# A change to a kernel

A Trainium2 kernel in raw Bass. Each change is traced through the code before it is run; then its result is given, and at the end why.

## The inputs

From the reference program:

~~~python
D_MODEL = 1024
BATCH = 1
SEQ = 512
DEPTH = 1
CHUNK = 64
MEM_LEN = 256
Q_BLOCK = 128
EPS = 1e-6
RET_HEADS = 4
RET_DK = D_MODEL // RET_HEADS
RET_DV = 2 * RET_DK
RET_THETA_BASE = 10000.0
DIFF_HEADS = 8
DIFF_DK = D_MODEL // (2 * DIFF_HEADS)
DIFF_DV = 2 * DIFF_DK
ROPE_THETA = 500000.0
ROT_DIM = DIFF_DK // 4
LAMBDA_INIT_SCALE = 0.1
MEM_HEADS = 4
MEM_DH = D_MODEL // MEM_HEADS
D_FF = 2816
N_BRANCHES = 3
RET_QK_W = RET_HEADS * RET_DK
RET_V_W = RET_HEADS * RET_DV
DIFF_QK_W = DIFF_HEADS * 2 * DIFF_DK
DIFF_V_W = DIFF_HEADS * DIFF_DV
MEM_Q_W = MEM_HEADS * MEM_DH
GATE_W = N_BRANCHES * D_MODEL
IN_SPLITS = (RET_QK_W, RET_QK_W, RET_V_W, RET_V_W, DIFF_QK_W, DIFF_QK_W, DIFF_V_W, MEM_Q_W, GATE_W)
D_IN = int(sum(IN_SPLITS))
IN_OFFSETS = tuple(int(o) for o in np.cumsum(IN_SPLITS)[:-1])
DEPTH_2 = 2
A_HEADS = 4
A_DK = 128
A_DV = 128
CONV_K = 4
B_HEADS = 4
B_DK = 128
B_DV = 128
C_HEADS = 16
C_KV_HEADS = 4
C_GROUP = C_HEADS // C_KV_HEADS
C_HD = 64
def setup_inputs(seed=0):
    out = dict(first_inputs(seed))
    for name, value in second_inputs(seed + 1).items():
        if name != "x":
            out[name + "_2"] = value
    return out
def setup_inputs(seed=0):
    import zlib
    import numpy as np
    out = dict(_drawn_inputs(seed))
    spreads = {}
    factors = {'b_gate': 8.0,
     'mem_norm': 8.0,
     'mem_q_norm': 8.0,
     'mem_k_norm': 8.0,
     'i_bias_b_2': 200.0,
     'diff_q_norm': 7.387,
     'diff_k_norm': 8.0,
     'diff_lambda_q1': 6.206,
     'diff_lambda_k1': 8.0,
     'diff_lambda_q2': 6.114,
     'diff_lambda_k2': 8.0,
     'diff_subln': 6.778,
     'ffn2_norm': 7.231,
     'sinks_c_2': 2.765}
    for name, (base, spread) in spreads.items():
        noise = np.random.default_rng([zlib.crc32(name.encode()), seed]).standard_normal(out[name].shape)
        drawn = base * np.exp(spread * noise) if base else spread * noise
        out[name] = __import__('jax').numpy.asarray(drawn.astype(out[name].dtype))
    for name, factor in factors.items():
        out[name] = (out[name] * factor).astype(out[name].dtype)
    return out
~~~

## The kernel

This version passes the check below. Parts that the changes do not touch are left out, as marked.

~~~python
from contextlib import ExitStack
import math
import numpy as np
import concourse.bass as bass
from concourse import mybir
F32 = mybir.dt.float32
F32R = mybir.dt.float32r
I32 = mybir.dt.int32
ALU = mybir.AluOpType
ACT = mybir.ActivationFunctionType
AX = mybir.AxisListType.X
T = 512
D = 1024
EPS = 1e-6
PT = 4
RR = 4
RS = 6
# ... lines 18 to 25 left out
def constants():
# ... lines 27 to 51 left out
    dm = np.zeros((128, 4, 4, 128), np.float32)
# ... lines 53 to 112 left out
VOFF = {}
NVEC = 0
for _k, _n, _ in VEC:
    VOFF[_k] = NVEC
    NVEC += _n
KNOWN = {}
class Marks:
    def __init__(self, ctx, nc, known):
        self.ctx, self.nc, self.known = ctx, nc, known
        self.sems, self.count, self.value, self.step = {}, {}, {}, 0
    def sem(self, part):
        if part not in self.sems:
            self.sems[part] = self.ctx.enter_context(self.nc.semaphore(part))
        return self.sems[part]
    def up(self, engine, name, *i, by=1):
        part = engine + "_" + name.partition("_")[0]
        self.count[part] = self.count.get(part, 0) + by
        assert (name, *i) not in self.value, (name, *i)
        self.value[name, *i] = part, self.count[part], self.step
        return self.sem(part), by
    def at(self, name, *i):
        if not self.known:
            return self.sem("any"), 1
        part, count, _ = self.known[name, *i]
        return self.sem(part), count
# ... lines 138 to 142 left out
WG, WU, WD = ("ffn1_w_gate", "ffn2_w_gate"), ("ffn1_w_up", "ffn2_w_up"), ("ffn1_w_down", "ffn2_w_down")
O_RQ, O_RK, O_RV, O_RG, O_DQ, O_DK, O_DV, O_MQ, O_G = 0, 1024, 2048, 4096, 6144, 7168, 8192, 9216, 10240
BOFF = 2056
MQS = (0, 1, 4, 2, 3, 5, 6, 7)
# ... lines 147 to 163 stand in the diff
    for h in range(4):
        if h == 0:
            p += [("r_open", k) for k in range(8)] + [("fac", "nmix"), ("r_lin", 0, 3), ("bc", "nmix"), ("r_tab",)]
# ... lines 167 to 181 left out
def plan_diff():
    wide = [x for m in range(8) for x in (("g", 0, m), ("r_out", 3, m))] + [("g", 1, m) for m in range(8)] + [("mq", m) for m in range(3)]
# ... lines 184 to 187 left out
        before = f[:2] if f[0][0] == "r_out" else f[:1]
# ... lines 189 to 221 left out
def plan_ab():
# ... lines 223 to 227 left out
    wide = {}
    def pair(a, b, fills, xs):
# ... lines 230 to 245 left out
    def ml(h, first=True):
# ... lines 247 to 276 left out
def plan_swa():
    p = [("so", k) for k in range(8)] + [("fac", "nc1"), ("sl", 1), ("bc", "nc1"), ("sq", 8), ("sq", 9), ("sq", 0), ("sq", 1)]
    p += [("sv", k) for k in range(8)] + [("sr", 8), ("sr", 9), ("sr", 0), ("sr", 1), ("ss", 0), ("ss", 1)]
    def step(n):
# ... lines 281 to 332 left out
STEPS = split(plan())
def between(a, b):
    return STEPS[STEPS.index(a):STEPS.index(b)] if b else STEPS[STEPS.index(a):]
ORDER = [
# ... lines 337 to 362 left out
    [
# ... lines 364 to 366 left out
        ("mx", 0, 1), ("mkn", 3), ("ms", 0, 2), ("mx", 0, 2), ("ms", 0, 3), ("mx", 0, 3), ("mt", 0, 0), ("ms", 1, 0), ("mx", 1, 0), ("mt", 0, 1),
        ("ms", 1, 1), ("mx", 1, 1), ("mt", 0, 2), ("ms", 1, 2), ("mt", 0, 3), ("g", 2, 0), ("mx", 1, 2), ("mo", 0), ("ms", 1, 3), ("mx", 1, 3),
        ("ms", 2, 0), ("mx", 2, 0), ("mt", 1, 0), ("mt", 1, 1), ("ms", 2, 1), ("mx", 2, 1), ("mt", 1, 2), ("ms", 2, 2), ("mx", 2, 2), ("mt", 1, 3),
        ("g", 2, 1), ("mo", 1), ("mt", 2, 0), ("ms", 2, 3), ("mx", 2, 3), ("ms", 3, 0), ("mt", 2, 1), ("mt", 2, 2), ("ms", 3, 1), ("mx", 3, 0),
        ("mx", 3, 1), ("ms", 3, 2), ("ms", 3, 3), ("mt", 2, 3), ("mx", 3, 2), ("mx", 3, 3), ("g", 2, 2),
# ... lines 372 to 378 stand in the diff
        ("m_v", 0, 3), ("m_v", 0, 4), ("m_v", 0, 5), ("m_v", 0, 1), ("c", 0, 2), ("fk", 0), ("m_v", 0, 2), ("gv", 1), ("m_v", 0, 6), ("fq", 0),
        ("m_v", 0, 7), ("c", 1, 1), ("gs",), ("n", 0), ("c", 1, 0), ("m_q", 0), ("dec", 0), ("fk", 1), ("kk", 0), ("LT", 0), ("c", 1, 2), ("fq", 1),
# ... lines 381 to 440 left out
PLAN = (between(STEPS[0], ("d_v", 0))
# ... lines 442 to 490 left out
def turns(engine):
    place = {s: n + LATE[engine][s] + math.copysign(0.5, LATE[engine][s]) if s in LATE[engine] else n for n, s in enumerate(PLAN)}
    return sorted((p, min(n, math.floor(p)), s) for n, (s, p) in enumerate(place.items()))
MUL, ADD, SUB, MAX, MIN, POW = ALU.mult, ALU.add, ALU.subtract, ALU.max, ALU.min, ALU.pow
# ... lines 495 to 498 left out
def program(nc, x_in, mem_in, p_in, pos1, pos2, lam_in, vec_in, cst_in, dm_in, wst, out, total, dry=False):
    blocks = []
    with ExitStack() as ctx:
        sb = lambda n, s, d=F32: ctx.enter_context(nc.sbuf_tensor(n, s, d))
        PS = ctx.enter_context(nc.psum_tensor("PS", [128, 8, 512], F32))
# ... lines 504 to 511 stand in the diff
        TAB = sb("TAB", [128, 4, T])
        VC = sb("VC", [128, NVEC])
# ... lines 514 to 516 left out
        RBT = sb("RBT", [128, T + 256])
        RB, RBM = RBT[:, 0:T], RBT[:, T:T + 256]
# ... lines 519 to 521 left out
        marks = Marks(ctx, nc, {} if dry else KNOWN)
        at = marks.at
# ... lines 524 to 526 left out
        vcol = lambda k, i=0: VC[:, VOFF[k] + i:VOFF[k] + i + 1]
# ... lines 528 to 530 left out
        as4 = lambda ap: ap.rearrange("p (a c) -> p a c", c=128)
        f32 = lambda ap: ap.bitcast(F32)
        x, acc, ar, tmp, tab = [(lambda i, a=a: a[:, i, :]) for a in (X, ACC, AR, TMP, TAB)]
        DM = AR[:, 16:20, :].rearrange("p a t -> p (a t)")
        memv = AR[:, 16:20, :].rearrange("p a t -> p (a t)").rearrange("p (k t) -> p k t", k=8)
        mkv = AR[:, 8:12, :].rearrange("p a t -> p (a t)").rearrange("p (k t) -> p k t", k=8)
        mem_p = lambda i: AR[:, 18 + i // 2, 256 * (i % 2):256 * (i % 2) + 256]
# ... lines 538 to 543 stand in the diff
        lv_x, lv_u = [(lambda h, n=n: half(slot(h, "X"), n)) for n in range(2)]
        lv_t = lambda h: half(slot(h, "T"), 0)
        p_sum = lambda h: ar((18, 19, 5, 14)[h])
        convs = [tuple(s[1:]) for s in PLAN if s[0] == "c"]
# ... lines 548 to 557 left out
        NORM = {"n1": ("a", 1 / D, 8, 4, 1, 1.0), "nmix": ("b", 1 / D, 8, 4, 1, 1.0), "nmem": ("c", 1 / D, 8, 2, 1, 1.0),
# ... lines 559 to 573 left out
        def nw(n):
            st, _, _, nt, ncol, _ = NORM[n]
# ... lines 576 to 594 left out
        def added(l, m):
            return ("x_ple", 1, m) if l else ("lo", "nc1", m)
        def sq(n, k):
            if n == "n1":
                return ar(k)
# ... lines 600 to 606 stand in the diff
            given[i] = turn[0]
            before, last_out[i], bank_of[label] = last_out[i], label, i
            return [before] if before else []
        def psum(*label):
            return PS[:, bank_of[label], :]
        def tensor(e):
            def up(name, *i):
                return marks.up("pe", name, *i)
            def bank(*label):
                for mark in lend(label):
                    e.wait_ge(*at(*mark))
# ... lines 618 to 640 stand in the diff
                hh, ll = (HH, HL) if opd == "H" else (AH, AL)
                for j, k in enumerate(ks):
                    w = block(name, l, rowlist[j] if rowlist else [(rows + 128 * j, 1, 128)], cols)
                    hi, lo = need(k) if need else (None, None)
                    if hi:
                        e.wait_ge(*at(*hi))
                    z = mm3(o, w, hh[:, k, 0:n], ll[:, k, 0:n], j == 0, j == len(ks) - 1, lo)
                z.then_inc(*up("mm", *done))
            def row_of(outs, k, first, last, tiles, opd, need=None, done=None, rowlist=None):
                hh, ll = (HH, HL) if opd == "H" else (AH, AL)
                for j, (o, (name, l, cols)) in enumerate(zip(outs, tiles)):
                    w = block(name, l, rowlist[k] if rowlist else [(128 * k, 1, 128)], cols)
                    hi, lo = need if need and j == 0 else (None, None)
                    if hi:
                        e.wait_ge(*at(*hi))
                    z = mm3(o, w, hh[:, k, :], ll[:, k, :], first, last, lo)
                if done:
                    z.then_inc(*up("mm", *done))
# ... lines 659 to 674 stand in the diff
                if done:
                    z.then_inc(*up("mm", *done))
            def columns(o, col, q, ind, first, nt=4):
# ... lines 678 to 693 left out
            cc = lambda c0, n=128: [(c0, 1, n)]
            opened = {}
            sel = lambda h: CST[0:4, C_ID + h:C_ID + h + 1].to_broadcast([4, 128])
            e.wait_ge(*at("warm"))
            for _ in range(WARM):
# ... lines 699 to 705 stand in the diff
                    o = bank("var", n)
                    e.wait_ge(*at("gathered_fin" if n in ("nfin", "n1") else "gathered", n, last(n)))
                    if last(n) == K - 1:
                        across(o, sq(n, 0)).then_inc(*up("mm", "fac", n))
                    else:
                        columns(o, 0, sq(n, 0), one1, True, NORM[n][3])
                        e.wait_ge(*at("square", n, K - 1))
                        columns(o, 0, sq(n, K - 1), one1, False, NORM[n][3]).then_inc(*up("mm", "fac", n))
                elif kind == "bc":
                    spread(i[0], ("rb", i[0]), ("bc", i[0]))
                elif kind == "f_open":
                    f, k = i
                    n = ("n1", "nff")[f]
                    if k == 0:
                        opened[kind] = [bank(w, f, m) for m in (0, 1) for w in ("gate", "up")]
                    tiles = [(w[f], 0, cc(128 * m)) for m in (0, 1) for w in (WG, WU)]
                    row_of(opened[kind], k, k == 0, k == 7, tiles, "H", (("hi", n, k), ("lo", n, k)), ("f_open", f) if k == 7 else None)
                elif kind == "f_extra":
# ... lines 724 to 733 stand in the diff
                    lin(("down", f, gi, m), ("x_ffn", f, gi, m), WD[f], 0, cc(128 * m), [4 * (gi % 2) + j for j in range(len(g))], "A",
                        (lambda k: (("act_hi", f, g[k % 4]), ("act_lo", f, g[k % 4]))) if m == 0 else None, rows=128 * g[0])
                elif kind == "r_open":
# ... lines 737 to 739 left out
                    tiles = [("w_in", 0, [(O_RQ, 2, 128)]), ("w_in", 0, [(O_RQ + 1, 2, 128)]), ("w_in", 0, [(O_RK, 2, 128)])]
# ... lines 741 to 807 left out
                elif kind == "d_sc":
                    h, q = i
                    nk = 128 * (q + 1)
                    for r in range(2):
                        o, lo = bank("d_exp", h, q, r), 64 * r
# ... lines 813 to 904 left out
                elif kind == "ab_open":
# ... lines 906 to 908 left out
                    tiles = [("w_in_ab_2", 0, cc(512 * j)) for j in range(3)]
# ... lines 910 to 982 left out
                elif kind == "l":
                    h, lv, part = i
                    c, T_, U_, X_ = lv_c(h), lv_t(h), lv_u(h), lv_x(h)
                    L, U = as4(slot(h, "L")), as4(slot(h, "U"))
                    lo, hi = slice(0, 64), slice(64, 128)
# ... lines 988 to 1034 left out
                elif kind == "s":
                    h, t, part = i
# ... lines 1037 to 1174 left out
                elif kind == "ss":
                    u, ip = i[0] // 2, i[0] % 2
                    kt = ar(8 + u // 4)
                    for f in range(2):
                        o, lo = bank(*(("s_sink", i[0]) if f else ("s_scaled", i[0], 0))), 64 * f
# ... lines 1180 to 1210 left out
        s_v = AR[:, 10:12, :].rearrange("p a t -> p (a t)").rearrange("p (t c) -> p t c", t=4)
        s_p = lambda n: (AR[:, 12 + 2 * (n % 4):14 + 2 * (n % 4), :] if n % 4 < 2 else ACC[:, 2 * (n % 4) - 4:2 * (n % 4) - 2, :]).rearrange(
# ... lines 1213 to 1218 stand in the diff
            def tt(o, a, b, op):
                return e.tensor_tensor(o, a, b, op)
            def ts(o, a, s1, s2, op0, op1=None):
                return e.tensor_scalar(o, a, s1, s2, op0, op1) if op1 is not None else e.tensor_scalar(o, a, s1, None, op0)
            def stt(o, a, s, b, op0, op1):
                return e.scalar_tensor_tensor(out=o, in0=a, scalar=s, in1=b, op0=op0, op1=op1)
            def sums(n):
                _, _, _, nt, nc_, _ = NORM[n]
                return psum("var", n)[:, 0:64 * nt].rearrange("p (t c) -> p t c", t=nt)[:, :, 0:nc_]
            def summed(n):
                e.wait_ge(*at("mm", "fac", n))
# ... lines 1230 to 1232 left out
            def d_added(h, j):
                o = psum(*(("d_added", h, 1) if j else ("d_wide", h))).rearrange("p (t g c) -> p t g c", t=4, g=2)
                e.wait_ge(*(at("mm", "fac", ("nd", h)) if j else at("mm", "d_across", h)))
                e.reduce_sum(nsum(("nd", h))[:, :, 2 * j:2 * j + 2], o, AX).then_inc(*up("d_added", h, j))
            def variance(n, done=None):
# ... lines 1238 to 1240 left out
                if n[0] == "nd":
# ... lines 1242 to 1245 left out
                    stt(nwt(n, 0)[:, :, 0:2], nsum(n)[:, :, 0:2], 64.0 * mult, eps_mix[:, :, 0:2], MUL, ADD).then_inc(*up("var", n))
                elif n[0] == "nq":
                    ts(nq_eps(n[1]), summed(n), 128.0 * EPS * mult, 128.0 * EPS * EPS, MUL, ADD).then_inc(*up("var", n))
                elif n[0] in ("nr", "nk") or last(n) == NORM[n][2] - 1:
                    ts(nwt(n, 0), summed(n), mult, EPS, MUL, ADD).then_inc(*up("var", n))
                elif n == "nqm":
                    e.wait_ge(*at("mm", *done))
                    ts(nwt(n, 0), sums(n), 256.0 * mult, 256.0 * EPS, MUL, ADD).then_inc(*up("var", n))
                else:
                    e.wait_ge(*at("mm", *(done or ("fac", n))))
                    ts(nwt(n, 0), sums(n), mult, EPS, MUL, ADD).then_inc(*up("var", n))
            def scaled_variance(n, eps):
# ... lines 1258 to 1260 left out
                stt(nwt(n, 0), summed(n), NORM[n][1] / post ** 2, eps, MUL, ADD).then_inc(*up("var", n))
            def low(n, k, src, w):
                e.wait_ge(*at("hi", n, k))
                stt(HL[:, k, :], src, w, f32(HH[:, k, :]), MUL, SUB).then_inc(*up("lo", n, k))
            def gather(n, k):
                e.wait_ge(*at("square", n, k))
                if k > 1:
                    e.wait_ge(*at("gathered_fin", n, k - 1))
                tt(sq(n, 0), sq(n, 0), sq(n, k), ADD).then_inc(*up("gathered_fin", n, k))
# ... lines 1270 to 1273 left out
            bc4 = lambda k: VC[:, VOFF[k]:VOFF[k] + 4].unsqueeze(1).to_broadcast([128, 4, 4])
            v4 = lambda i: SC[:, i, :].rearrange("p (t h) -> p t h", t=4)
            z2 = lambda i: Z[:, i, :].rearrange("p (a t h) -> p a t h", a=2, t=4)
            of_head = lambda i, h: v4(i)[:, :, h:h + 1].to_broadcast([128, 4, 128])
# ... lines 1278 to 1286 stand in the diff
                        e.wait_ge(*at("nfin_eps"))
                        scaled_variance(n, nwt("na", 2))
                    else:
                        variance(n)
                    if n == "nfin":
                        e.wait_ge(*at("var", n))
                        ts(nwt("na", 2), nwt(n, 0), EPS, None, MUL).then_inc(*up("nfin_eps"))
                elif kind == "bc":
                    n = i[0]
                    e.wait_ge(*at("mm", "bc", n))
                    if n == "nmem":
                        e.tensor_copy(RBM, psum("rb", n)[:, 0:256]).then_inc(*up("rb", n))
                    elif n not in ("nab", "ns0", "nco", "ns1"):
                        e.tensor_copy(RB, psum("rb", n)).then_inc(*up("rb", n))
                    if n not in ("nab", "ns0", "nco", "ns1"):
                        e.wait_ge(*at("rb", n))
                elif kind == "f_open":
                    f, k = i
                    if f == 0:
                        if k == 4:
                            e.wait_ge(*at("cst"))
# ... lines 1308 to 1322 stand in the diff
                elif kind == "f_down":
                    f, gi, m = i
                    e.wait_ge(*at("mm", "down", f, gi, m))
                    if gi:
                        e.wait_ge(*at("x_ffn", f, gi - 1, m))
                    stt(x(m), psum("x_ffn", f, gi, m), 0.5, x(m), MUL, ADD).then_inc(*up("x_ffn", f, gi, m))
                    if gi == 5 and f == 0:
                        e.wait_ge(*at("x_ffn", f, gi, m))
                        low("nmix", m, x(m), vcol("mix", m))
                    elif gi == 5:
                        if 0 < m <= last("nfin"):
                            gather("nfin", m)
                        e.wait_ge(*at("x_ffn", f, gi, m))
                        low("na", m, x(m), small("d", "fg", 8)[:, m:m + 1])
                elif kind == "tab":
# ... lines 1338 to 1345 left out
                    if j < 2 - f:
# ... lines 1347 to 1349 left out
                        ts(ar(2), ar(1), CST[:, inv:inv + 1], None, MUL).then_inc(*up("angle", f, j, 1))
                        e.wait_ge(*at("angle", f, j, 1))
                        ts(ar(3), ar(2), 1.0 / (2 * math.pi), MAGIC, MUL, ADD).then_inc(*up("angle", f, j, 2))
# ... lines 1353 to 1685 left out
                elif kind == "LT":
                    h = i[0]
                    L, o, lo, hi = as4(slot(h, "L")), as4(psum("LT", h)), slice(0, 64), slice(64, 128)
# ... lines 1689 to 1713 left out
                elif kind == "l":
                    h, lv, part = i
                    c, T_, U_, U = lv_c(h), lv_t(h), lv_u(h), as4(slot(h, "U"))
                    lo, hi = slice(0, 64), slice(64, 128)
# ... lines 1718 to 1753 left out
                elif kind == "s":
                    h, t, part = i
# ... lines 1756 to 1916 left out
                elif kind == "ss":
# ... lines 1918 to 1941 left out
                    ts(st[:, 2, :], top, -1.0, None, MUL).then_inc(*up("s_neg", n))
                    tt(s4(3), sk, t4, SUB).then_inc(*up("s_sink", n))
# ... lines 1944 to 1956 left out
                elif kind == "sc":
# ... lines 1958 to 1968 stand in the diff
            def act(o, a, f, bias=None, scale=1.0, accum=None):
                kw = {"scale": scale}
                if bias is not None:
                    kw["bias"] = bias
                if accum is not None:
                    kw["accum_out"] = accum
                return e.activation(o, a, f, **kw)
            def square(n, k, src, scale=1.0):
                nt = NORM[n][3]
                if k > 2 and n != "n1":
                    e.wait_ge(*at("gathered_fin" if n == "nfin" else "gathered", n, k - 2))
                act(sq(n, k)[:, 0:128 * nt], src, ACT.Square, scale=scale).then_inc(*up("square", n, k))
            def high(n, k, src, w):
                act(HH[:, k, :], src, ACT.Copy, scale=w).then_inc(*up("hi", n, k))
            gains = lambda i: vcol("gains", i)
            panels = 0
            e.wait_ge(*at("vec"))
            for marks.step, s, (kind, *i) in turns("scalar"):
                if kind == "f_open" and i[0] == 0:
                    k = i[1]
                    e.wait_ge(*at(f"x{k}"))
                    high("n1", k, x(k), vcol("ffn1", k))
# ... lines 1991 to 2002 stand in the diff
                    e.wait_ge(*at("act", f, m))
                    if j == 0 and gi > 1:
                        e.wait_ge(*at("mm", "down", f, gi - 2, 7))
                    elif j == 0 and f:
                        e.wait_ge(*at("mm", "wo", 7))
                    act(AH[:, 4 * (gi % 2) + j, :], tmp(2 + m % 2), ACT.Copy).then_inc(*up("act_hi", f, m))
                elif kind == "f_down" and i[1] == 5:
# ... lines 2010 to 2016 stand in the diff
                    else:
# ... lines 2018 to 2034 left out
                elif kind == "r_v" and i[1] == 7:
# ... lines 2036 to 2041 left out
                    for t in range(4):
                        act(ar(4 + t), psum("r_v", h, t), ACT.Copy, scale=nr("nmix")[:, t, 0:1]).then_inc(*up("r_v", h, t))
# ... lines 2044 to 2201 left out
                elif kind == "l" and i[1] and i[2] == 0:
                    h, lv, _ = i
# ... lines 2204 to 2339 left out
                elif kind == "sp":
                    u = i[0]
                    e.wait_ge(*at("mm", "swa_rb", u))
                    act(s_rec(u), psum("swa_rb", u), ACT.Copy).then_inc(*up("swa_rb", u))
                elif kind == "sc":
                    u = i[0]
                    e.wait_ge(*at("swa_scaled", u))
                    act(AH[:, u, :], psum("swa_lo", u), ACT.Copy).then_inc(*up("swa_hi", u))
        def gpsimd(e):
            def up(name, *i):
                return marks.up("pool", name, *i)
            def tt(o, a, b, op):
                return e.tensor_tensor(o, a, b, op)
# ... lines 2353 to 2358 left out
            def power(n):
# ... lines 2360 to 2365 left out
                else:
                    tt(w[:, 1, :], w[:, 0, :], neghalf.to_broadcast([128, nc_]), POW).then_inc(*up("factor", n))
            panels = 0
            e.wait_ge(*at("vec"))
# ... lines 2370 to 2378 stand in the diff
                elif kind in ("r_fac", "d_f", "d_t1", "fk", "zf", "m_f"):
# ... lines 2380 to 2385 stand in the diff
                    e.wait_ge(*at("act_hi", f, m))
                    tt(AL[:, k, :], tmp(2 + m % 2), f32(AH[:, k, :]), SUB).then_inc(*up("act_lo", f, m))
                elif kind == "f_down" and i[1] == 5 and 0 < i[2] <= last(("nmix", "na")[i[0]]):
# ... lines 2389 to 2399 left out
                elif kind == "r_fin":
                    h = i[0]
                    for m in range(4):
                        k = 4 * (h % 2) + m
                        e.wait_ge(*at("r_hi", h, m))
                        tt(AL[:, k, :], tmp(m), f32(AH[:, k, :]), SUB).then_inc(*up("r_lo", h, m))
# ... lines 2406 to 2410 left out
                elif kind == "d_t2":
                    h = i[0]
                    e.wait_ge(*at("do_hi", h))
                    tt(AL[:, h, :], tmp(6), f32(AH[:, h, :]), SUB).then_inc(*up("do_lo", h))
# ... lines 2415 to 2443 left out
                elif kind == "u":
# ... lines 2445 to 2447 left out
                    tt(AL[:, k, :], tmp(m % 4), f32(AH[:, k, :]), SUB).then_inc(*up("u_lo", l, m))
# ... lines 2449 to 2460 left out
                elif kind == "sx":
# ... lines 2462 to 2466 left out
                    e.tensor_copy(half(s_rec(n // 2), n % 2), st[:, 5, :].unsqueeze(2).to_broadcast([128, 4, 64])).then_inc(*up("s_rec", n))
# ... lines 2468 to 2472 left out
        def sync(e):
            def land(name, *i):
                return marks.up("dma", name, *i, by=16)
# ... lines 2476 to 2486 stand in the diff
                if k < 4:
                    panel(k)
                    panels += 1
# ... lines 2490 to 2496 stand in the diff
                    f = i[0]
                    if f:
                        e.wait_ge(*at("mm", "ms", 3, 3))
# ... lines 2500 to 2506 stand in the diff
                elif kind == "ple":
                    l, t = i
                    pv = p_in[l].rearrange("(k p) t -> p k t", p=128)
                    if t == 0:
                        e.wait_ge(*(at("mm", "fac", ("nq", 3)) if l == 0 else at("s_roped", 7)))
                    else:
                        e.wait_ge(*at("u_lo", l, 31))
                    for k in range(2):
                        e.dma_start(tmp(2 + k), pv[:, k, :]).then_inc(*land(f"p{k}", l, t))
                elif kind == "e" and i[0] == 1:
                    m = i[1]
                    e.wait_ge(*at("x_ple", 1, m))
                    e.dma_start(ov[:, m, :], x(m)).then_inc(*land("out", m))
# ... lines 2520 to 2536 left out
    for j, (name, l, rows, cols) in enumerate(blocks):
# ... lines 2538 to 2547 left out
def _declare(bacc, npan):
# ... lines 2549 to 2554 left out
    args = [nc.dram_tensor(f"in_{k}", s, d, kind="ExternalInput").ap() for k, (s, d) in shapes.items()]
    args.append(nc.dram_tensor("out_0", (D, T), F32, kind="ExternalOutput").ap())
    return nc, args
def kernel(**inputs):
# ... lines 2559 to 2564 left out
    blocks = program(nc, *args, total=n)
    c, dm = constants()
# ... lines 2567 to 2581 left out
~~~

## The check

Each version is built for the chip and then run in the instruction-level simulator with its race detector on. The run must end, and the outputs must be finite and agree with the reference within bounds. A version can fail by a data race, a semaphore race, a deadlock, NaN or inf, wrong values, a read of memory that it has not written, or a refusal by the build. The simulator fills memory that was never written with NaN and refuses most reads of bytes that still belong to an earlier tile.

## Change 1, to the kernel above

~~~diff
--- before.py
+++ after.py
@@ -147,17 +147,31 @@
 SLOT = [dict(q=0, k=1, v=2, T=3, qd=4, L=5, at=6, U=7, X=8), dict(q=9, k=10, v=11, T=12, qd=13, L=14, at=15, U=16, X=17),
         dict(q=7, k=8, v=18, T=0, qd=1, L=2, at=6, U=3, X=4), dict(q=16, k=17, v=19, T=9, qd=10, L=11, at=15, U=12, X=13)]
 def plan_ffn(f):
-    p = [("f_open", f, k) for k in range(8)]
     n = ("n1", "nff")[f]
-    p += [("fac", n), ("f_extra", f), ("bc", n)]
+    p = [("f_open", f, k) for k in range(6)] + [("f_sum", f, 0), ("f_open", f, 6), ("f_open", f, 7)]
+    p += [("fac", n), ("f_sum", f, 1), ("f_extra", f), ("bc", n)]
+    p += [("f_up", f, 0, 0, 0), ("f_sum", f, 2), ("f_up", f, 0, 1, 1), ("f_sum", f, 3)]
     tabs = [("tab", f, j) for j in range(1 if f else 3)]
+    wide = []
     for gi, g in enumerate(GROUPS):
-        for j, m in enumerate(g):
-            p.append(("f_up", f, gi, j, m))
-            if gi and j % 2 and tabs:
-                p.append(tabs.pop(0))
+        for m in g:
+            if m == 2:
+                wide.append(("f_up", f, 1, 0, 2))
+            elif m > 2:
+                wide += [("f_pair", f, m, k) for k in range(4)]
         if gi:
-            p += [("f_down", f, gi - 1, m) for m in range(8)]
+            wide += [("f_down", f, gi - 1, m) for m in range(8)]
+    due = {}
+    for n, s in enumerate(wide):
+        p.append(s)
+        if s[0] == "f_pair" and s[3] == 3:
+            m = s[2]
+            due[n + 1] = ("f_gate", f, m)
+            due[n + 2] = ("f_up", f, (m + 2) // 4, (m - 2) % 4, m)
+        if n in due:
+            p.append(due[n])
+        if s[0] == "f_down" and s[3] == 3 and tabs:
+            p.append(tabs.pop(0))
     return p + [("f_down", f, 5, m) for m in range(8)]
 def plan_ret():
     p = []
@@ -372,7 +386,7 @@
     ],
     [
         ("f_open", 1, 0), ("f_open", 1, 1), ("wo", 7), ("f_open", 1, 2), ("f_open", 1, 3), ("f_open", 1, 4), ("fac", "nff"), ("f_open", 1, 5),
-        ("f_open", 1, 6), ("f_open", 1, 7),
+        ("f_sum", 1, 0), ("f_open", 1, 6), ("f_open", 1, 7), ("f_sum", 1, 1),
     ],
     [
         ("fac", "na"), ("ab_open", 6), ("ab_open", 7), ("ab_gl",), ("bc", "na"), ("ab_gt",), ("gv", 0), ("c", 0, 1), ("m_v", 0, 0), ("c", 0, 0),
@@ -504,8 +518,12 @@
         X = sb("X", [128, 8, T])
         HH, HL = sb("HH", [128, 8, T], F32R), sb("HL", [128, 8, T], F32R)
         AH, AL = sb("AH", [128, 8, T], F32R), sb("AL", [128, 8, T], F32R)
+        acc_at = -(-nc.sbuf_base // 32) * 32
         ACC = sb("ACC", [128, 8, T])
+        ar_at = -(-nc.sbuf_base // 32) * 32
         AR = sb("AR", [128, NSLOT, T])
+        SH = nc.alloc_sbuf_tensor_at("SH", [128, 4, 4, T // 2], F32R, offset=acc_at)
+        SL = nc.alloc_sbuf_tensor_at("SL", [128, 4, 4, T // 2], F32R, offset=ar_at + 8 * T * 4)
         RAW = sb("RAW", [128, RR, PT * 128])
         WH, WL = sb("WH", [128, RS, PT * 128], F32R), sb("WL", [128, RS, PT * 128], F32R)
         CST = sb("CST", [128, NCST])
@@ -538,6 +556,9 @@
         g_tile = lambda br, m: (tmp(0) if br == 0 else ar(6 + m) if br == 1 and m < 6 else tab(m - 6) if br == 1
                                 else tab(m) if m < 4 else tmp(m % 2))
         slot = lambda h, n: ar(SLOT[h][n])
+        two = lambda ap: ap.rearrange("p (a c) -> p a c", a=2)
+        summed_half = lambda k: AR[:, 16 + 2 * (k % 2):18 + 2 * (k % 2), :].rearrange("p a (b c) -> p (a b) c", b=2)
+        joint = AR[:, 6:8, :].rearrange("p a (b c) -> p (a b) c", b=2)
         m_value = lambda t: (tmp(4), tab(3))[t // 2][:, 256 * (t % 2):256 * (t % 2) + 256]
         half = lambda ap, n: ap[:, 256 * n:256 * n + 256].rearrange("p (t c) -> p t c", c=64)
         lv_c, lv_l = [(lambda h, n=n: half(tmp(5 + h % 2), n)) for n in range(2)]
@@ -600,7 +621,7 @@
             s, a, b = {"na": (0, 1, 2), "nmem": (6, 0, 1), "nf0": (0, 1, 2), "nf1": (0, 1, 2), "nc1": (0, 1, 2)}.get(n, (6, 4, 5))
             return tmp(s if k == 0 else (a, b)[(k - 1) % 2])
         bank_of, last_out, given, turn, lent = {}, [None] * 8, [0] * 8, [0], {}
-        started = []
+        started, stream, mixes = [], [], {}
         def lend(label):
             i = min(range(8), key=lambda b: (marks.step_of(*last_out[b]) if last_out[b] else -1, given[b]))
             turn[0] += 1
@@ -618,23 +639,46 @@
                 return PS[:, bank_of[label], :]
             def block(name, l, rows, cols):
                 i = len(blocks)
-                p, c = i // PT, (i % PT) * 128
+                new, c = i % PT == 0, (i % PT) * 128
                 blocks.append((name, l, rows, cols))
-                if i % PT == 0:
+                if new:
+                    stream.append(("whole", i // PT))
+                p = len(stream) - 1
+                if new:
                     e.wait_ge(*at("panel_hi", p))
-                return i, WH[:, p % RS, c:c + 128], WL[:, p % RS, c:c + 128]
+                return (p, new, c), WH[:, p % RS, c:c + 128], WL[:, p % RS, c:c + 128]
+            def quad(tiles, k):
+                assert len(blocks) % PT == 0
+                stream.append(("part", len(blocks) // PT))
+                stream.append(("mixed", len(blocks) // PT))
+                mixes[len(stream) - 1] = len(mixes)
+                for r in (128 * k, 128 * k + 512):
+                    for name, l, cols in reversed(tiles):
+                        blocks.append((name, l, [(r, 1, 128)], cols))
+                return len(stream) - 2
+            def mm_part(o, p, c, xh, xl, first, new=False):
+                w, lo = WH[:, p % RS, c:c + 128], WL[:, p % RS, c:c + 128]
+                if new:
+                    e.wait_ge(*at("panel_hi", p))
+                z = mm(o, w, xh, first, False)
+                if new and p:
+                    z.then_inc(*up("panel_used", p - 1))
+                mm(o, w, xl, False, False)
+                if new:
+                    e.wait_ge(*at("panel_lo", p))
+                return mm(o, lo, xh, False, True)
             def mm(o, l, r, a, z):
                 return e.matmul(o, l, r, start=a, stop=z, skip_group_check=True)
             def mm3(o, w, xh, xl, a, z, need_lo=None):
-                i, h, lo = w
+                (p, new, _), h, lo = w
                 first = mm(o, h, xh, a, False)
-                if i % PT == 0 and i:
-                    first.then_inc(*up("panel_used", i // PT - 1))
+                if new and p:
+                    first.then_inc(*up("panel_used", p - 1))
                 if need_lo:
                     e.wait_ge(*at(*need_lo))
                 mm(o, h, xl, False, False)
-                if i % PT == 0:
-                    e.wait_ge(*at("panel_lo", i // PT))
+                if new:
+                    e.wait_ge(*at("panel_lo", p))
                 return mm(o, lo, xh, False, z)
             def lin(done, label, name, l, cols, ks, opd="H", need=None, n=T, rows=0, rowlist=None):
                 o = bank(*label)[:, 0:n]
@@ -659,16 +703,15 @@
             def tok_row(outs, k, name, l, col, ncol, opd, first, last, done=None):
                 hh, ll = (HH, HL) if opd == "H" else (AH, AL)
                 ws = [block(name, l, [(128 * k, 1, 128)], [(col + 128 * j, 1, 128)]) for j in range(ncol // 128)]
-                i = ws[0][0]
-                p, c = i // PT, (i % PT) * 128
+                p, new, c = ws[0][0]
                 assert c + ncol <= PT * 128
                 wh, wl = WH[:, p % RS, c:c + ncol], WL[:, p % RS, c:c + ncol]
-                if i % PT == 0:
+                if new:
                     e.wait_ge(*at("panel_lo", p))
                 for t, o in enumerate(outs):
                     xh, xl = hh[:, k, 128 * t:128 * t + 128], ll[:, k, 128 * t:128 * t + 128]
                     a = mm(o[:, 0:ncol], xh, wh, first, False)
-                    if t == 0 and i % PT == 0 and i:
+                    if t == 0 and new and p:
                         a.then_inc(*up("panel_used", p - 1))
                     mm(o[:, 0:ncol], xh, wl, False, False)
                     z = mm(o[:, 0:ncol], xl, wh, False, last)
@@ -699,7 +742,7 @@
                 z = mm(PS[:, 7, 0:128], quarter(ar(19), 0), quarter(ar(19), 0), True, True)
             z.then_inc(*up("mm", "warm"))
             for marks.step, (kind, *i) in enumerate(PLAN):
-                started.append(-(-len(blocks) // PT))
+                started.append(len(stream))
                 if kind == "fac":
                     n = i[0]
                     K = NORM[n][2]
@@ -724,10 +767,28 @@
                     lin(("gate", i[0], 2), ("gate", i[0], 2), WG[i[0]], 0, cc(256), range(8))
                 elif kind == "f_up":
                     f, gi, j, m = i
-                    if m > 1:
-                        if m > 2:
-                            lin(("gate", f, m), ("gate", f, m), WG[f], 0, cc(128 * m), range(8))
+                    if m == 2:
                         lin(("up", f, m), ("up", f, m), WU[f], 0, cc(128 * m), range(8))
+                elif kind == "f_pair":
+                    f, m, k = i
+                    if k == 0:
+                        opened[kind] = [bank(w, f, m) for w in ("gate_sum", "up_sum", "u_two", "u_three")]
+                    if m == 3:
+                        e.wait_ge(*at("sum_lo", f, k))
+                    g, u, b, c = opened[kind]
+                    le, ri = slice(0, 256), slice(256, 512)
+                    s = lambda j: (SH[:, k, j, :], SL[:, k, j, :])
+                    h = lambda k, t: (HH[:, k, t], HL[:, k, t])
+                    p = quad([(WG[f], 0, cc(128 * m)), (WU[f], 0, cc(128 * m))], k)
+                    mm_part(b[:, le], p, 128, *h(k, le), k == 0, True)
+                    mm_part(g[:, le], p, 384, *h(k + 4, le), k == 0)
+                    mm_part(u[:, le], p, 256, *s(3), k == 0)
+                    mm_part(u[:, ri], p + 1, 0, *s(0), False, True)
+                    mm_part(c[:, le], p + 1, 128, *s(2), k == 0)
+                    mm_part(b[:, ri], p + 1, 256, *s(1), False)
+                    z = mm_part(g[:, ri], p + 1, 384, *h(k + 4, ri), False)
+                    if k == 3:
+                        z.then_inc(*up("mm", "pair", f, m))
                 elif kind == "f_down":
                     f, gi, m = i
                     g = GROUPS[gi]
@@ -1213,6 +1274,13 @@
             "p i (f c) -> p (i f) c", f=2)
         s_pt = lambda u: AR[:, 16:20, :] if u % 2 == 0 else ACC[:, 4:8, :]
         s_rec = lambda u: tmp((0, 1, 4, 6)[u % 4])
+        def starts(s):
+            n = len(stream)
+            if PLAN[s][:2] == ("f_open", 0):
+                return min(PLAN[s][2] + 3, RS)
+            return min(n, started[s + 1] - 1 + RS)
+        def mix_tile(p):
+            return tmp(4 + mixes[p] % 3)
         def vector(e):
             def up(name, *i):
                 return marks.up("dve", name, *i)
@@ -1278,9 +1346,26 @@
             trib = tri.unsqueeze(1).to_broadcast([128, 4, 128])
             idb = CST[:, C_I64:C_I64 + 64].unsqueeze(1).to_broadcast([128, 4, 64])
             row = lambda i: ACC[0:4, i, :]
+            panels, spots = 0, sorted(mixes)
+            before_mix = dict(zip(spots[3:], spots))
             e.wait_ge(*at("vec"))
             e.memset(quarter(ar(19), 0), 0.0).then_inc(*up("warm"))
-            for marks.step, _, (kind, *i) in turns("vector"):
+            for marks.step, s, (kind, *i) in turns("vector"):
+                while panels < starts(s):
+                    p = panels
+                    part, r = stream[p]
+                    if part == "mixed":
+                        b, t = RAW[:, r % RR, :], mix_tile(p)
+                        e.wait_ge(*at(f"raw{r % RR}", r))
+                        if mixes[p] > 2:
+                            e.wait_ge(*at("panel_lo", before_mix[p]))
+                        tt(as4(t[:, 0:256]), b[:, 0:128].unsqueeze(1).to_broadcast([128, 2, 128]), as4(b[:, 128:384]),
+                           SUB).then_inc(*up("mix_one", p))
+                        e.wait_ge(*at("mix_one", p))
+                        tt(t[:, 256:384], b[:, 256:384], t[:, 0:128], SUB).then_inc(*up("mix_two", p))
+                        e.wait_ge(*at("mix_two", p))
+                        tt(t[:, 384:512], b[:, 384:512], t[:, 256:384], SUB).then_inc(*up("mixed", p))
+                    panels += 1
                 if kind == "fac":
                     n = i[0]
                     if n == "na":
@@ -1308,15 +1393,52 @@
                         low("n1", k, x(k), vcol("ffn1", k))
                         if k:
                             gather("n1", k)
+                elif kind == "f_sum":
+                    f, k = i
+                    w, w4 = [vcol(("ffn1", "ffn2")[f], k + j) for j in (0, 4)]
+                    b, o = two(ar(5)), summed_half(k)
+                    x1, x2 = two(x(k)), two(x(k + 4))
+                    if k or f == 0:
+                        e.wait_ge(*(at("sum_four", f, k - 1) if k else at("gathered_fin", "n1", 5)))
+                    ts(b, x1, w, None, MUL).then_inc(*up("sum_base", f, k))
+                    if k > 1:
+                        e.wait_ge(*at("sum_lo", f, k - 2))
+                    e.wait_ge(*at("sum_base", f, k))
+                    stt(o[:, 0], x2[:, 1], w4, b[:, 1], MUL, ADD).then_inc(*up("sum_one", f, k))
+                    tt(o[:, 2], b[:, 1], b[:, 0], SUB)
+                    e.wait_ge(*at("sum_one", f, k))
+                    tt(o[:, 1], o[:, 0], b[:, 0], SUB).then_inc(*up("sum_two", f, k))
+                    e.wait_ge(*at("sum_two", f, k))
+                    stt(o[:, 3], x2[:, 0], w4, o[:, 1], MUL, SUB).then_inc(*up("sum_four", f, k))
+                elif kind == "f_gate":
+                    f, m = i
+                    q = tmp(m % 2)
+                    e.wait_ge(*at("p_one", f, m))
+                    tt(joint[:, 3], two(psum("u_two", f, m))[:, 1], joint[:, 0], ADD).then_inc(*up("u_two", f, m))
+                    e.wait_ge(*at("u_two", f, m))
+                    tt(joint[:, 2], two(psum("u_three", f, m))[:, 0], joint[:, 3], ADD).then_inc(*up("u_three", f, m))
+                    tt(joint[:, 1], two(psum("up_sum", f, m))[:, 1], joint[:, 3], ADD).then_inc(*up("u_four", f, m))
+                    e.wait_ge(*at("u_three", f, m))
+                    tt(two(q), two(psum("gate_sum", f, m)), joint[:, 0:3:2], ADD).then_inc(*up("gate_sum", f, m))
+                    e.wait_ge(*at("gate_sum", f, m))
+                    tt(q, q, RB, MUL).then_inc(*up("gate", f, m))
                 elif kind == "f_up":
                     f, gi, j, m = i
                     q, r = tmp(m % 2), tmp(2 + m % 2)
-                    e.wait_ge(*at("mm", *(("f_open", f) if m < 2 else ("gate", f, m))))
-                    tt(q, psum("gate", f, m), RB, MUL).then_inc(*up("gate", f, m))
+                    if m < 3:
+                        e.wait_ge(*at("mm", *(("f_open", f) if m < 2 else ("gate", f, m))))
+                        tt(q, psum("gate", f, m), RB, MUL).then_inc(*up("gate", f, m))
                     if m > 1:
                         e.wait_ge(*at("act_lo", f, m - 2))
+                    if m == 2:
                         e.wait_ge(*at("mm", "up", f, m))
-                    tt(r, psum("up", f, m), RB, MUL).then_inc(*up("up", f, m))
+                    if m < 3:
+                        tt(r, psum("up", f, m), RB, MUL).then_inc(*up("up", f, m))
+                    else:
+                        e.wait_ge(*at("u_four", f, m))
+                        tt(two(r), two(psum("up_sum", f, m)), joint[:, 1:3], ADD).then_inc(*up("up_sum", f, m))
+                        e.wait_ge(*at("up_sum", f, m))
+                        tt(r, r, RB, MUL).then_inc(*up("up", f, m))
                     e.wait_ge(*at("silu", f, m))
                     e.wait_ge(*at("up", f, m))
                     tt(r, q, r, MUL).then_inc(*up("act", f, m))
@@ -1958,11 +2080,6 @@
                     u = i[0]
                     e.wait_ge(*at("swa_hi", u))
                     tt(AL[:, u, :], psum("swa_lo", u), f32(AH[:, u, :]), SUB).then_inc(*up("swa_lo", u))
-        def starts(s):
-            n = -(-len(blocks) // PT)
-            if PLAN[s][:2] == ("f_open", 0):
-                return min(PLAN[s][2] + 3, RS)
-            return min(n, started[s + 1] - 1 + RS)
         def scalar(e):
             def up(name, *i):
                 return marks.up("act", name, *i)
@@ -1991,12 +2108,27 @@
                     square("n1", k, x(k))
                 while panels < starts(s):
                     p = panels
-                    e.wait_ge(*at(f"raw{p % RR}", p))
+                    part, r = stream[p]
+                    if part == "mixed":
+                        e.wait_ge(*at("mixed", p))
+                    else:
+                        e.wait_ge(*at(f"raw{r % RR}", r))
                     if p >= RS:
                         e.wait_ge(*at("panel_used", p - RS))
-                    act(WH[:, p % RS, :], RAW[:, p % RR, :], ACT.Copy).then_inc(*up("panel_hi", p))
+                    c = 128 if part == "part" else 0
+                    act(WH[:, p % RS, c:], mix_tile(p) if part == "mixed" else RAW[:, r % RR, c:], ACT.Copy).then_inc(*up("panel_hi", p))
                     panels += 1
-                if kind == "f_up":
+                if kind == "f_sum":
+                    f, k = i
+                    e.wait_ge(*at("sum_four", f, k))
+                    act(SH[:, k], summed_half(k), ACT.Copy).then_inc(*up("sum_hi", f, k))
+                elif kind == "f_gate":
+                    f, m = i
+                    e.wait_ge(*at("mm", "pair", f, m))
+                    if m > 3:
+                        e.wait_ge(*at("gate_sum", f, m - 1))
+                    act(joint[:, 0], two(psum("u_two", f, m))[:, 0], ACT.Copy).then_inc(*up("p_one", f, m))
+                elif kind == "f_up":
                     f, gi, j, m = i
                     e.wait_ge(*at("gate", f, m))
                     act(tmp(m % 2), tmp(m % 2), ACT.Silu).then_inc(*up("silu", f, m))
@@ -2010,7 +2142,7 @@
                     f, gi, m = i
                     e.wait_ge(*at("x_ffn", f, gi, m))
                     if m == 0:
-                        e.wait_ge(*at("mm", "up", f, 21))
+                        e.wait_ge(*at("mm", "pair", f, 21))
                     if f == 0:
                         high("nmix", m, x(m), vcol("mix", m))
                         square("nmix", m, x(m))
@@ -2370,9 +2502,11 @@
             for marks.step, s, (kind, *i) in turns("gpsimd"):
                 while panels < starts(s):
                     p = panels
-                    h = WH[:, p % RS, :]
+                    part, r = stream[p]
+                    c = 128 if part == "part" else 0
+                    h = WH[:, p % RS, c:]
                     e.wait_ge(*at("panel_hi", p))
-                    tt(WL[:, p % RS, :], RAW[:, p % RR, :], f32(h), SUB).then_inc(*up("panel_lo", p))
+                    tt(WL[:, p % RS, c:], mix_tile(p) if part == "mixed" else RAW[:, r % RR, c:], f32(h), SUB).then_inc(*up("panel_lo", p))
                     panels += 1
                 if kind == "fac":
                     power(i[0])
@@ -2380,6 +2514,10 @@
                     power(({"r_fac": "nr", "d_f": "nd", "d_t1": "nt", "fk": "nk", "zf": "no", "m_f": "nml"}[kind], i[0]))
                 elif kind in ("nqm", "nkm"):
                     power(kind)
+                elif kind == "f_sum":
+                    f, k = i
+                    e.wait_ge(*at("sum_hi", f, k))
+                    tt(SL[:, k], summed_half(k), f32(SH[:, k]), SUB).then_inc(*up("sum_lo", f, k))
                 elif kind == "f_up":
                     f, gi, j, m = i
                     k = 4 * (gi % 2) + j
@@ -2476,11 +2614,15 @@
             xv = x_in.rearrange("(k p) t -> p k t", p=128)
             ov = out.rearrange("(k p) t -> p k t", p=128)
             n = -(-len(blocks) // PT)
+            spot = [p for p, (part, _) in enumerate(stream) if part != "mixed"]
             panels = 0
-            def panel(p):
-                if p >= RR:
-                    e.wait_ge(*at("panel_lo", p - RR))
-                e.dma_start(RAW[:, p % RR, :], wst[p]).then_inc(*land(f"raw{p % RR}", p))
+            def panel(r):
+                if r >= RR:
+                    p = spot[r - RR]
+                    e.wait_ge(*at("panel_lo", p))
+                    if stream[p][0] == "part":
+                        e.wait_ge(*at("mixed", p + 1))
+                e.dma_start(RAW[:, r % RR, :], wst[r]).then_inc(*land(f"raw{r % RR}", r))
             e.dma_start(VC[:, :], vec_in).then_inc(*land("vec"))
             for k in range(8):
                 e.dma_start(x(k), xv[:, k, :]).then_inc(*land(f"x{k}"))
@@ -2490,7 +2632,7 @@
             e.dma_start(CST[:, :], cst_in).then_inc(*land("cst"))
             for s, (kind, *i) in enumerate(PLAN):
                 marks.step = s
-                while panels < min(n, started[s + 1] + RS + 2):
+                while panels < n and spot[panels] < started[s + 1] + RS + 2:
                     panel(panels)
                     panels += 1
                 if kind == "f_up" and i[3] == 2:
@@ -2500,7 +2642,9 @@
                     e.dma_start(ar(0).bitcast(I32), (pos1, pos2)[f]).then_inc(*land("pos", f))
                     if f == 0:
                         e.dma_start(ar(4)[:, 0:256], lam_in).then_inc(*land("lamq"))
-                        e.dma_start(DM, dm_in).then_inc(*land("dm"))
+                if kind == "f_gate" and i == [0, 5]:
+                    e.wait_ge(*at("sum_lo", 0, 3))
+                    e.dma_start(DM, dm_in).then_inc(*land("dm"))
                 elif kind == "mload":
                     e.wait_ge(*at("mm", "d_turn", 7, 3))
                     e.dma_start(memv, mem_in.rearrange("(k p) t -> p k t", p=128)).then_inc(*land("memx"))
~~~

### Trace

1. Hunks in order.
- `plan_ffn`: adds steps `f_sum`, `f_pair`, `f_gate`; moves `tab` and `f_down`. `ORDER` gains `("f_sum", 1, 0)` and `("f_sum", 1, 1)`.
- Buffers: `SH` laid over `ACC`, `SL` over `AR` slots 8..15; views `summed_half` (slots 16..19) and `joint` (slots 6, 7).
- PE: `stream` replaces panel arithmetic; `quad`, `mm_part`, `f_pair` with four banks.
- `starts` moved; `mix_tile` in tmp 4..6.
- Vector: mixing loop, `f_sum`, `f_gate`, new `f_up`. Scalar: "part" and "mixed" panels, `sum_hi`, `p_one`. Pool: same panels, `sum_lo`. Sync: RAW reuse waits, DM load moved.

2. Algebra. `quad` writes, for rows k then k+4, `reversed(tiles)`: columns 0: U1, 128: G1, 256: U2, 384: G2. The mixed tile is U1-G1, U1-U2, U2-U1+G1, G2-U2+U1-G1. With X11, X12 the token halves of tile k and X21, X22 of k+4, the sums are s0=X22+X12, s1=s0-X11, s2=X12-X11, s3=X21-s1.
Products: b left G1·X11, b right (U2-U1+G1)·s1, c (U1-U2)·s2, g left G2·X21, g right (G2-U2+U1-G1)·X22, u left U2·s3, u right (U1-G1)·s0.
- Gate left is G1X11+G2X21. Gate right is g right+P1+b right+c: X22 gives G2, X12 gives G1, X11 cancels.
- Up left is u left+u right+P1+b right: X21 gives U2, X11 gives U1, X22 and X12 cancel.
- Up right is u right+P1+b right+c: X22 gives U2, X12 gives U1, X11 cancels.
The `joint` indices 0:3:2 and 1:3 match these sums. The values are right.

3. PSUM flags. Does a start flag erase a half? For b, `b[:, le]` starts at k=0, and `b[:, ri]` follows with `False`. The Trainium skill (PSUM) says a start clears the bank's bits and a later matmul without it overwrites where a bit is clear. The same order holds for g (left starts) and u (left starts); c uses only its left half. No second start comes at k=1..3. Closed.

4. Banks. Pair m holds four banks until `f_gate` m and `f_up` m, which stand after `f_pair` m+1, k=0 and k=1. So pair m+1 opens four others, eight in all, and pair m+2 needs pair m's, whose marks come earlier in the plan. `u_two`'s bank is read by ACT (`p_one`) and then DVE, which waits `p_one`; `up_sum`'s mark follows both of its reads. The last read of each bank carries or precedes its label.

5. Sums. `SH` is 4·4·256·4 = 16384 bytes, `ACC` 8·512·4 = 16384; `SL` covers slots 8..15 exactly. First trip f=0, k=0: `at("gathered_fin", "n1", 5)` covers ar(5), a square tile. x(0) and x(4) were landed through the waits on `hi`. k=1 writes slot 19, which the warm matmuls read; `fac n1` on the vector queue already waited for a later PE mark. k=2 waits `sum_lo` of k=0 before reusing slots 16, 17. `o[:, 2]` has no increment; does scalar read it early? The later `sum_four` comes from the same strict FIFO vector queue, after two further waits. ar(5) is rewritten only after the previous `sum_four`. PE at m=3 waits `sum_lo`, which follows `sum_hi`.

6. f=1 has no opening wait for ar(5), ACC or AR 8..19. Could an old reader remain? x(0) and x(4) are read after `low("nff", ...)` for k=4, and those follow `wo` outputs, which contract all eight branch tiles. The consumers of the branch buffers thereby precede. The exact `wo` lines are left out, but the dependency is visible in `AH` waiting `("mm", "wo", 7)`.

7. Panels. Numbers for f=0: opens 0..7, extra 8..9, up 10..11, so the first part is 12 and the first mixed 13. Vector reaches 13 when `starts` exceeds 13, at `f_extra` (started 10, +5 = 15). Its raw slot needs `panel_lo` of 8, which needs `panel_used(2)`: long past. Mixed 19 is the fourth mix: it waits `panel_lo` of 13, which needs `panel_used(7)`, incremented by panel 8. Vector does not wait for a PE step that needs its own later output. A general bound: the tile being reused is at least six stream places back, at most started-2, inside the window already converted.
At `f_sum(0,0)` the bound jumps to 11; scalar needs at most `panel_used(4)`, made by the first matmul of `f_open` 5. Closed.

8. RAW reuse. A part panel's slot is read by ACT, Pool and the three DVE mixes. `panel(r)` waits `panel_lo` of the part and `mixed` of p+1, the last mix. `WH[:, .., 0:128]` of a part is not written, and `mm_part` uses only 128, 256, 384. `panel_used(p)` fires on the first matmul of p+1, after all uses of p.

9. tmp 4..6. nmix squares use tmp(6), 4, 5. Do they overlap late mixes? Scalar at `f_down` 5, m=0 waits `("mm", "pair", f, 21)`, after all `panel_lo` of mixes. At f=1 the nff squares end by `("mm", "fac", "nff")`, which vector awaits before `f_extra`. Scalar's wait on `("mm", "pair", f, 21)` also keeps HH until the pairs end.

10. Gate chain. `joint[:, 0]` is rewritten after `gate_sum` of m-1; slots 1..3 are rewritten by DVE after its own `up_sum` of m-1. Reads after writes have `u_two`, `u_three`, `u_four`, `gate_sum`, `up_sum` waits. Each DVE op has one PSUM input. tmp(m%2) was last used by `act` of m-2, and `act_lo` of m-2 guards tmp(2+m%2). AH: group gi>1 waits `down` gi-2, whose steps stand before its pairs.

11. DM. `i == [0, 5]` compares lists and matches. It waits `sum_lo(0,3)`, the last use of slots 16..19 in f=0; the load still precedes retention. Whether omitted `tab` lines use slots 6, 7 cannot be seen. `len(blocks) % PT` holds for f=0: 32+8+8, quads of 4, downs 8·2 or 8·4; for f=1 the middle counts are left out, though the visible row loops come in eights.

12. Allocation. `acc_at` is the 32-byte rounding of `sbuf_base` just before ACC is placed, and likewise AR; no space is added. Whether the allocator rounds likewise is not printed. F32R operands are written by ACT, DVE and Pool as F32R.

13. Weighing. No fault follows from the printed lines. The riskiest access is the DVE mix into tmp 4..6 running ahead, closed by `e.wait_ge(*at("panel_lo", before_mix[p]))`, and its RAW tile by `at("mixed", p + 1)`. The forecast is a pass, with some doubt over omitted lines that may touch the overlaid slots.

Verdict before the run: it passes the check (chance of passing: 75 in 100).

### Result

The version failed with a data race.

~~~text
RaceCondition: Single-core race (core 0)
WRITE(AR) without proper synchronization with prior op READ(AR) which is PE instruction #111, but this WRITE is only synchronized with PE instructions through #87. The current op is SDMA packets on HWDGE queue of SP (qSPDynamicHW) engines 0,1,2,3,4,5,6,7,8,9,10,11,12,13,14,15 (#26 on engine 0).
Prior Instruction I-198 :  PE Matmult wait:S[dve_gathered]>=7 out=[dt.float32@PS_set+2048:[[4096, 128], [1, 128]]] in=[dt.float32@CST_set:[[1224, 128], [1, 128]], dt.float32@AR_set:[[10240, 128], [1, 128]]] start_tensor_calc=True stop_tensor_calc=True is_transpose=True tile_size=(128, 128) tile_position=(0, 0) 
Current Instruction I-35436 :  SP DMACopy out=[dt.int32@AR_set:[[10240, 128], [1, 512]]] in=[dt.int32@in_pos1_set:[[512, 128], [1, 512]]] queue=qSPDynamicHW mode=Copy oob_is_err=True cce_op=AluOpType.bypass single_packet=False ant_dge_precooked=True  update:S[dma_pos]+=16
~~~

## Trying a fix

The message says the `pos1` DMA (`dma_pos`) overwrites AR while PE #111, the `("fac", "n1")` matmul over the square sum in `ar(0)`, may still read it; only PE through #87 is ordered. For f=0 that DMA has no wait of its own and leaned on RAW reuse. At `("f_up", 0, 1, 0, 2)` the old loop reached panel 19, hence `panel_lo` 15 and `panel_used` 9. Now `spot[panels] < started[s + 1] + RS + 2` stops at panel 15: `panel_lo` 11, `panel_used` 5, the first matmul of `f_open` 6. Two `f_open` steps of 12 matmuls separate 87 from 111. The repair must order the DMA after that reader. A wait before it also covers `lam_in` into `ar(4)`; widening the panel window would leave the order implicit.

~~~diff
--- before.py
+++ after.py
@@ -2640,4 +2640,5 @@
                     if f:
                         e.wait_ge(*at("mm", "ms", 3, 3))
+                    e.wait_ge(*at("mm", "fac", ("n1", "nff")[f]))
                     e.dma_start(ar(0).bitcast(I32), (pos1, pos2)[f]).then_inc(*land("pos", f))
                     if f == 0:
~~~

The wait counts the very matmul that reads `ar(0)`, and it follows all gathers, so the `ar(4)` load is ordered too. It cannot deadlock: the panels that this `fac` needs were issued earlier on the same queue. For f=1 it replaces ordering that the shorter window lost. The remaining risk is a second fault hidden behind this one, likely in left-out `tab` lines or in the overlaid slots. Chance of passing: 77 in 100.

The patched version passed the check.

The pass confirms that the race is gone. It was not run on a chip. For f=0 the new wait counts the last PE read of `ar(0)` before the load, so it cures the fault and keeps the change.

For f=1 the try is wrong that the wait replaces lost ordering. The `nff` squares lie in `tmp`, so that `fac` does not read `ar(0)`. The printed `ORDER` also puts `("fac", "nff")` before `("f_open", 1, 5)`. The shorter window still reaches at least the first matmul of `("f_open", 1, 6)`, by the same count as for f=0, so for f=1 the new wait adds no order. The assembly of `PLAN` around that list is left out, and no run tested the f=1 wait alone.

## Why change 1 failed

The deciding rule, from the message and the code, is that a DMA that overwrites bytes which another engine reads needs a wait that reaches the last reader of those bytes. Before the change the position load for f=0 had no wait of its own either: the RAW panel waits issued earlier on the sync queue reached past `("fac", "n1")` and protected it by accident. A chip could be harmed too: the Trainium skill says that engines run unsynchronized and DMA engines do not wait on semaphores, so the load can replace the sums before the matmul reads them.

The trace in hindsight. No step visited the `pos` load. Step 11 went through the same sync hunk, closed `DM` with `sum_lo(0,3)`, and passed over `e.dma_start(ar(0).bitcast(I32), (pos1, pos2)[f])`, a context line whose f=0 branch has no wait. The trace did not ask whether that unchanged line kept its ordering.

Step 8 quoted `panel(r)` but checked its waits only for RAW reuse. It did not ask which other sync DMAs had leaned on those waits, although the bound had changed from panel numbers to stream places, with mixed places costing no DMA. Step 7 already held the needed facts: the first part at 12 and `panel_used` six places back. `sq("n1", k)` returning `ar(k)` is printed too.

Step 13 therefore ranked the wrong access as riskiest, and its claim that no fault follows from the printed lines is false. Step 4 is also inexact, without harm here: after the last pair of a group (5, 9, 13, 17, 21) the next two wide steps are `f_down` steps, so `f_gate` and `f_up` stand after those and not after `f_pair` of m+1. The counts in steps 7 and 8 hold on recounting.

The patched version puts an explicit wait at the load, so its order no longer depends on the panel window.

To carry over. When a change makes a DMA queue issue fewer prefetches before a given step, recount the deepest wait that queue has passed there. Then check every later unguarded DMA on it, unchanged lines included, against the last accesses, reads and writes, of its destination.
